# A change to a kernel

A Trainium2 kernel in raw Bass. Each change is traced through the code before it is run; then its result is given, and at the end why.

## The inputs

From the reference program:

~~~python
D_MODEL = 1024
BATCH = 1
SEQ = 512
DEPTH = 1
D_MIX = D_MODEL
D_LRU = D_MIX // 2
D_CONV = D_MIX - D_LRU
LRU_HEADS = 8
LRU_HEAD_DIM = D_LRU // LRU_HEADS
LRU_CONV_WIDTH = 4
LRU_C = 8.0
LRU_A_MIN = 0.9
LRU_A_MAX = 0.999
CONV_GROUPS = 8
CONV_GROUP_DIM = D_CONV // CONV_GROUPS
CONF_KERNEL = 31
PEER_HEADS = 8
PEER_N_KEYS = 128
PEER_N_EXPERTS = PEER_N_KEYS ** 2
PEER_D_QUERY = 256
PEER_HALF = PEER_D_QUERY // 2
PEER_TOPK = 16
PEER_BLOCK = 128
EPS = 1e-6
DEPTH_2 = 2
N_A_LAYERS = DEPTH_2 // 2
N_B_LAYERS = DEPTH_2 - N_A_LAYERS
MEM_TOKENS = 256
D_FF = 2816
HEAD_DIM = 64
MEM_HEADS = 4
MEM_WIDTH = MEM_HEADS * HEAD_DIM
MLSTM_HEADS = 4
MLSTM_HEAD_DIM = 192
MLSTM_WIDTH = MLSTM_HEADS * MLSTM_HEAD_DIM
MLSTM_CHUNK = 128
CONV_WIDTH = 4
DILATED_GROUPS = ((128, 1), (512, 4), (2048, 16))
HEADS_PER_GROUP = 4
N_DIL_HEADS = HEADS_PER_GROUP * len(DILATED_GROUPS)
DIL_WIDTH = N_DIL_HEADS * HEAD_DIM
A_IN_WIDTH = 4 * MLSTM_WIDTH + 2 * MLSTM_HEADS + MEM_WIDTH
def setup_inputs(seed=0):
    out = dict(first_inputs(seed))
    for name, value in second_inputs(seed + 1).items():
        if name != "x":
            out[name + "_2"] = value
    return out
def setup_inputs(seed=0):
    import zlib
    import numpy as np
    out = dict(_drawn_inputs(seed))
    spreads = {}
    factors = {'lru_b_rg': 6.167,
     'lru_b_ig': 5.49,
     'beta_lru': 3.066,
     'beta_conv': 2.846,
     'ffn1_norm_2': 4.884,
     'ffn2_norm_2': 5.554,
     'mix_norm_2': 4.38,
     'mem_norm_2': 8.0,
     'mem_q_norm_2': 8.0,
     'mem_k_norm_2': 8.0,
     'a_h_norm_2': 5.69,
     'b_q_norm_2': 8.0,
     'kv_norm_2': 8.0,
     'kv_k_norm_2': 8.0,
     'rel_bias_2': 3.005}
    for name, (base, spread) in spreads.items():
        noise = np.random.default_rng([zlib.crc32(name.encode()), seed]).standard_normal(out[name].shape)
        drawn = base * np.exp(spread * noise) if base else spread * noise
        out[name] = __import__('jax').numpy.asarray(drawn.astype(out[name].dtype))
    for name, factor in factors.items():
        out[name] = (out[name] * factor).astype(out[name].dtype)
    return out
~~~

## The kernel

This version passes the check below. Parts that the changes do not touch are left out, as marked.

~~~python
# ... lines 1 to 3 stand in the diff
from concourse import mybir
FP = mybir.dt.float32
FR = mybir.dt.float32r
BF = mybir.dt.bfloat16
U32 = mybir.dt.uint32
ALU = mybir.AluOpType
ACT = mybir.ActivationFunctionType
AX = mybir.AxisListType.X
P = 128
T = 512
D = 1024
DC = D // P
TT = T // P
EPS = 1e-6
# ... lines 18 to 20 left out
CONF_TAPS, CONF_LEFT = 31, 15
HEADS, KEYS, TOPK = 8, 128, 16
HP = 2 * HEADS
# ... lines 24 to 26 left out
FC = FF // P
MEM_T, MEM_HEADS, HD = 256, 4, 64
LAYERS = 2
ATT_SCALE = HD ** -0.5
ML_HEADS, ML_HD = 4, 192
ML_W = ML_HEADS * ML_HD
ML_CHUNKS = ML_W // P
ML_TAPS = 4
DIL_HEADS, DIL_PER_GROUP = 12, 4
DIL_W = DIL_HEADS * HD
# ... lines 37 to 57 left out
IDENT, ONES, BLOCK, COUNT = 0, P, 2 * P, 3 * P
CONST_COLUMNS = 4 * P
TOEP = T + P
class Machine:
    def __init__(self, nc, ctx):
        self.nc, self.ctx = nc, ctx
        self.x = self.tensor("residual", DC, T)
        self.n_hi = self.tensor("normed_high", DC, T, dt=FR)
        self.n_lo = self.tensor("normed_low", DC, T, dt=FR)
# ... lines 67 to 69 left out
        self.sum = self.tensor("residual_squares", T)
        self.square = self.tensor("square", 2, T)
        self.const = self.tensor("constants", CONST_COLUMNS)
        self.vec = self.tensor("vectors", VEC_COLUMNS)
        self.banks = ctx.enter_context(nc.psum_tensor("banks", [P, 8, T], FP))
        self.bank = [self.banks[:, b, :] for b in range(8)]
# ... lines 76 to 79 left out
        self.low = self.sem("panels_low")
# ... lines 81 to 102 left out
class Space:
    def __init__(self, m, ctx, name, floats):
        self.m, self.floats, self.at = m, floats, 0
        m.spaces += 1
        self.region = m.tensor(f"{name}_space{m.spaces}", floats, ctx=ctx)
    def cut(self, at, *dims):
        n = int(np.prod(dims))
        assert at + n <= self.floats, (at, dims)
        flat = self.region[:, at:at + n]
        if len(dims) == 1:
            return flat
        if len(dims) == 2:
            return flat.rearrange("p (a b) -> p a b", a=dims[0])
        return flat.rearrange("p (a b c) -> p a b c", a=dims[0], b=dims[1])
    def take(self, *dims):
        view = self.cut(self.at, *dims)
        self.at += int(np.prod(dims))
        return view
class Scratch:
    def __init__(self, space, at):
        self.space, self.at = space, at
# ... lines 124 to 127 left out
        self.sem, self.base = m.sem(name), m.reached[name] if name in m.reached else 0
# ... lines 129 to 131 left out
        self.sem, self.n = sem, 0
    def step(self, eng, ins):
        ins.then_inc(self.sem, 1)
        self.n += 1
        eng.wait_ge(self.sem, self.n)
# ... lines 137 to 142 left out
def load_panel(m, sp, p, s, source, width=PANEL):
    sp.wait_ge(m.low, low_count(p - SLOTS))
    sp.dma_start(m.ring[:, s, 0:width], source).then_inc(m.loaded[s], 16)
def split_high(m, act, p, s, width=PANEL):
    turn, k = p
    act.wait_ge(m.loaded[s], turn * 16 + 16)
    act.wait_ge(m.half_used, turn * SLOTS + used_count(k - PARTS))
    m.nc.scalar.activation(m.w_hi[:, s % PARTS, 0:HALF], m.ring[:, s, 0:HALF], ACT.Copy).then_inc(m.half_high, 1)
    act.wait_ge(m.used, turn * SLOTS + used_count(k - PARTS))
    m.nc.scalar.activation(m.w_hi[:, s % PARTS, HALF:width], m.ring[:, s, HALF:width], ACT.Copy).then_inc(m.high, 1)
def split_next(m, act, turn, s, width=PANEL):
# ... lines 154 to 164 left out
def split_low_panel(m, pool, p, s, width=PANEL):
    for ready, done, at in ((m.half_high, m.half_low, slice(0, HALF)), (m.high, m.low, slice(HALF, width))):
        pool.wait_ge(ready, p + 1)
        m.nc.gpsimd.tensor_tensor(m.w_lo[:, s % PARTS, at], m.ring[:, s, at], m.w_hi[:, s % PARTS, at].bitcast(FP),
                                  ALU.subtract).then_inc(done, 1)
def part_products(m, pe, at, out, s, chunks, hi, lo, first, last, ready=None):
    half = HALF // P
    pe.wait_ge(m.half_low, at)
    for c in range(chunks):
        if c == half:
            pe.wait_ge(m.low, at)
# ... lines 176 to 179 left out
        m.nc.tensor.matmul(out, w_hi, hi(c), start=(first and c == 0), stop=False)
        m.nc.tensor.matmul(out, w_hi, lo(c), start=False, stop=False)
        ins = m.nc.tensor.matmul(out, w_lo, hi(c), start=False, stop=(last and c == chunks - 1))
# ... lines 183 to 185 left out
def n_hi(m, tokens=slice(0, T)):
    return lambda c: m.n_hi[:, c, tokens]
def n_lo(m, tokens=slice(0, T)):
# ... lines 189 to 196 left out
def panel_products(m, pe, n, tokens=slice(0, T), source=None):
    first, fill0 = m.panels, m.fills // SLOTS
    width = tokens.stop - tokens.start
    hi, lo = source or (n_hi(m, tokens), n_lo(m, tokens))
# ... lines 201 to 211 left out
def start(m, io, ahead):
# ... lines 213 to 215 left out
    with nc.Block() as block:
        @block.sync
        def _(sp):
            sp.dma_start(m.const[:, :], io["constants"]).then_inc(loaded, 16)
# ... lines 220 to 222 left out
            sp.sem_inc(m.low, SLOTS)
# ... lines 224 to 243 left out
def rms(m, src, dst, gain, chunks, width, scratch=None, residual=False):
# ... lines 245 to 252 left out
    with ExitStack() as ctx:
        space = scratch or Space(m, ctx, "norm", 10 * width)
        sq, out = space.cut(0, 4, width), space.cut(0, 8, width)
        root, inv = space.cut(8 * width, width), space.cut(9 * width, width)
        with nc.Block() as block:
            @block.scalar
            def _(act):
                for c in range(0 if residual else chunks):
                    if c >= 4:
                        act.wait_ge(summed.sem, summed.base + c - 3)
                    nc.scalar.activation(sq[:, c % 4, :], src(c), ACT.Square).then_inc(squared.sem, 1)
# ... lines 264 to 268 left out
                elif residual:
                    for c in range(chunks):
                        act.wait_ge(scaled.sem, scaled.base + c + 1)
                        nc.scalar.activation(out[:, c, :], src(c), ACT.Square).then_inc(high.sem, 1)
# ... lines 273 to 303 left out
def input_high(m, act, chunks, value, dst, scaled, high):
    for c in range(chunks):
        act.wait_ge(scaled.sem, scaled.base + c + 1)
        m.nc.scalar.activation(m.n_hi[:, dst + c, :], value(c), ACT.Copy).then_inc(high.sem, 1)
# ... lines 308 to 331 left out
class NextInput:
    def __init__(self, m, gain, hi, lo):
        self.m, self.gain, self.hi, self.lo = m, gain, hi, lo
# ... lines 335 to 339 left out
    def split_high(self, act, c):
        act.wait_ge(self.fresh.sem, self.fresh.base + c + 1)
        self.m.nc.scalar.activation(self.hi(c), self.m.x[:, c, :], ACT.Copy, scale=self.gain(c)).then_inc(self.high.sem, 1)
# ... lines 343 to 391 left out
        space = Space(m, ctx, "hybrid", 29904)
# ... lines 393 to 396 left out
def hybrid_branches(m, io, space, ahead):
    nc = m.nc
    C4 = LRU_C4
    take = space.take
# ... lines 401 to 410 left out
    inv = take(2 * C4, T)
# ... lines 412 to 430 left out
    V = m.v
    with nc.Block() as block:
# ... lines 433 to 465 left out
        def _(act):
# ... lines 467 to 471 left out
            for j in range(4 * C4):
                dst, func, left = kinds[j // C4]
# ... lines 474 to 479 left out
            for j in range(4 * C4):
                gate, way, c = j // (2 * C4), j // C4 % 2, j % C4
                act.wait_ge(gate_done, j + 1)
                dst = tanh if gate == 0 else gate_i
                bias = V("b_rg" if gate == 0 else "b_ig", way * C4 + c)
# ... lines 485 to 500 left out
        def _(dve):
# ... lines 502 to 521 left out
            for tap in range(LRU_TAPS):
                for c in range(C4):
                    src, w = x_pad[:, c, tap:tap + T], V("lru_w", tap * C4 + c)
# ... lines 525 to 560 left out
            for tap in range(CONF_TAPS):
                src, w = glu_pad[:, c, tap:tap + T], V("conf_w", c * CONF_TAPS + tap)
# ... lines 563 to 611 left out
GATHERED = 128
DENSE = T - GATHERED
COPIES = P // GATHERED
PICKS = HEADS * TOPK // COPIES
# ... lines 616 to 621 left out
SPREAD_T = 64
# ... lines 623 to 632 left out
def route(m, io, found):
# ... lines 634 to 639 left out
    s_done = m.sem("route_scores_done")
# ... lines 641 to 644 left out
    with ExitStack() as ctx:
        space = Space(m, ctx, "route", 26112 - SLOTS * GATHERED)
        take = space.take
# ... lines 648 to 654 left out
        top = take(HP, TOPK)
# ... lines 656 to 765 left out
def spread_gates(m, io, found, picked):
# ... lines 767 to 773 left out
    PAIR = 2
# ... lines 775 to 783 left out
    turned = m.sem("spread_turned")
# ... lines 785 to 787 left out
    G = io["gates"].rearrange("g p t n -> p g t n")
    with ExitStack() as ctx:
        space = Space(m, ctx, "spread", 2 * KEYS * SPREAD_T + 2 * DENSE + SLOTS * DENSE + TT * HEADS + KEYS)
# ... lines 791 to 808 left out
        with nc.Block() as block:
            @block.vector
            def _(dve):
# ... lines 812 to 824 left out
                for k in range(COPIES):
                    place, slots = slice(k * GATHERED, (k + 1) * GATHERED), slice(k * PICKS, (k + 1) * PICKS)
# ... lines 827 to 861 left out
            def _(pe):
# ... lines 863 to 870 left out
                with pe.Fori(0, U // SLOTS) as i:
                    for s in range(SLOTS):
# ... lines 873 to 875 left out
                        for b in range(BATCHES):
                            k = s * BATCHES + b
                            h, place = b // PAIR, b % PAIR
# ... lines 879 to 891 left out
            def _(act):
# ... lines 893 to 898 left out
                def turn(i, r):
                    act.wait_ge(gate_stored[r], i * 16 + 16)
                    for s in range(SLOTS):
                        activate(m, act, buffers, i * 2 + (turn0 + r), s, turn0 - U0 // SLOTS, activated, stored)
                        for b in range(BATCHES):
                            k = s * BATCHES + b
                            act.wait_ge(done, i * (2 * SLOTS * BATCHES) + (r * SLOTS * BATCHES + k + 2 * PAIR + 1))
                            out = stage[r][:, :, k * BATCH:(k + 1) * BATCH]
                            nc.scalar.activation(out.rearrange("p a t -> p t a"),
                                                 m.bank[4 + b][:, :].rearrange("p (t a) -> p t a", t=BATCH),
                                                 ACT.Copy).then_inc(evac, 1)
# ... lines 910 to 915 left out
            def _(sp):
                def turn(i, r):
                    for s in range(SLOTS):
                        k = r * SLOTS + s
                        load_panel(m, sp, i * (2 * SLOTS) + (first + SLOTS + k), s,
                                   panel(io["experts"], i * (2 * SLOTS) + (U0 + SLOTS + k)))
                        sp.wait_ge(activated, i * (2 * SLOTS) + (U0 + k + 1))
                        sp.dma_start(panel(io["parked"], i * (2 * SLOTS) + (U0 + k), DENSE), buffers[:, s, :])\
                          .then_inc(stored[s], 16)
                    sp.wait_ge(evac, i * (2 * SLOTS * BATCHES) + (r + 1) * SLOTS * BATCHES + BATCHES)
                    sp.dma_start(G[:, :, bass.ds(i * 2 + r, 1), :].rearrange("p g o n -> p (g o) n"),
                                 stage[r].rearrange("p (g j) t -> p g (j t)", g=EXPERT_GROUPS))\
                      .then_inc(gate_stored[r], 16)
# ... lines 929 to 967 left out
        self.turned = m.sem("picked_turned")
# ... lines 969 to 1006 left out
def parked_experts(m, io, picked):
# ... lines 1008 to 1013 left out
    N = PARKED * E
# ... lines 1015 to 1017 left out
    H = E // 2
    product = m.sem("parked_products")
    high = m.sem("parked_high")
    gated = m.sem("parked_gated")
    with ExitStack() as ctx:
        space = Space(m, ctx, "parked", 2 * E * DENSE + (2 + SLOTS) * DENSE)
# ... lines 1024 to 1027 left out
        hi = [m.tensor(f"parked_high{h}", E, DENSE, dt=FR, ctx=ctx) for h in range(2)]
        lo = [m.tensor(f"parked_low{h}", E, DENSE, dt=FR, ctx=ctx) for h in range(2)]
# ... lines 1030 to 1045 left out
        with nc.Block() as block:
            @block.sync
            def _(sp):
                def fetch(g, half):
                    sp.wait_ge(gated, g * E + (E if half else H))
                    places = slice(half * H * SPREAD_T, (half + 1) * H * SPREAD_T)
# ... lines 1052 to 1058 left out
                def group(g, ahead):
# ... lines 1060 to 1095 left out
            def _(pe):
# ... lines 1097 to 1102 left out
                def group(g, h):
# ... lines 1104 to 1113 left out
            def _(dve):
                def add(g, c):
# ... lines 1116 to 1138 left out
                for g in range(PARKED):
                    for c in range(E):
                        if g < PARKED - 1:
                            if c % H == 0:
                                dve.wait_ge(fetched[c // H], 32 * (g + 2))
# ... lines 1144 to 1152 left out
def experts(m, io, picked, ahead):
# ... lines 1154 to 1161 left out
    product = m.sem("expert_products")
    high = m.sem("expert_high")
    gated = m.sem("expert_gated")
    with ExitStack() as ctx:
        space = Space(m, ctx, "experts", E * DENSE + (SLOTS + 2) * DENSE)
# ... lines 1167 to 1169 left out
        hi = m.tensor("expert_high", E, DENSE, dt=FR, ctx=ctx)
        lo = m.tensor("expert_low", E, DENSE, dt=FR, ctx=ctx)
# ... lines 1172 to 1181 left out
        with nc.Block() as block:
# ... lines 1183 to 1208 left out
            def _(pe):
                def group(g, last):
# ... lines 1211 to 1233 left out
            def _(act):
# ... lines 1235 to 1241 left out
                for g in range(GROUPS):
                    for k in range(2 * E):
# ... lines 1244 to 1252 left out
                        if 1 <= k <= E:
                            act.wait_ge(product, g * E + k)
                            nc.scalar.activation(hi[:, k - 1, :], tmp[:, (k - 1) % 2, :], ACT.Copy).then_inc(high, 1)
# ... lines 1256 to 1264 left out
            def _(dve):
# ... lines 1266 to 1280 left out
                for g in range(GROUPS):
# ... lines 1282 to 1289 left out
                    for c in range(E):
# ... lines 1291 to 1293 left out
                        nc.vector.tensor_tensor(tmp[:, c % 2, :].rearrange("p (n t) -> p n t", t=SPREAD_T),
                                                buffers[:, c % SLOTS, :].rearrange("p (n t) -> p n t", t=SPREAD_T),
                                                by_token[:, :, c, :], ALU.mult).then_inc(product, 1)
# ... lines 1297 to 1327 left out
class NormedScale:
# ... lines 1329 to 1335 left out
        for bank, total in ((m.bank[6], m.sum[:, :]), (m.bank[7], m.square[:, 0, :])):
            m.nc.tensor.matmul(bank[:, :], m.const[:, ONES:ONES + P], total, start=True, stop=True)\
                .then_inc(self.summed.sem, 1)
    def root(self, act):
# ... lines 1340 to 1344 left out
        m.nc.scalar.activation(m.sum[:, :], m.sum[:, :], ACT.Sqrt).then_inc(self.rooted.sem, 1)
    def inverse(self, dve):
        m, vec, order = self.m, self.m.nc.vector, self.m.vector_order
# ... lines 1348 to 1359 left out
def swiglu(m, gate_w, up_w, down_w, ahead, source, scale=RowScale, then=None, in_place=False):
# ... lines 1361 to 1367 left out
    product = Count(m, "hidden_product", 2 * FC)
# ... lines 1369 to 1373 left out
    INSIDE = DC if in_place else 0
    with ExitStack() as ctx:
        sg = m.square
        hi = m.tensor(f"hidden_high{run}", FC - INSIDE, T, dt=FR, ctx=ctx)
        lo = m.tensor(f"hidden_low{run}", FC - INSIDE, T, dt=FR, ctx=ctx)
        at = lambda t, f: t[:, bass.ds(f, 1), :].rearrange("p o t -> p (o t)")
        def place(f):
            return (m.n_hi[:, f, :], m.n_lo[:, f, :]) if f < INSIDE else (hi[:, f - INSIDE, :], lo[:, f - INSIDE, :])
        with nc.Block() as block:
# ... lines 1383 to 1405 left out
            def _(pe):
# ... lines 1407 to 1409 left out
                with pe.Fori(0, 2) as i:
                    for k in range(DOWN // 2):
# ... lines 1412 to 1416 left out
                        part_products(m, pe, i * (DOWN // 2) + low_count(down + k), m.bank[b][:, :], k % SLOTS,
                                      DOWN_WIDTHS[part] // P, lambda c: place(part * 8 + c)[0],
                                      lambda c: place(part * 8 + c)[1], part == 0, part == 2).then_inc(m.used, 1)
# ... lines 1420 to 1438 left out
            def _(dve):
                def hidden(i, v, hi_at, lo_at):
# ... lines 1441 to 1444 left out
                    nc.vector.tensor_tensor(tile, m.bank[2 * v][:, :], m.sum[:, :], ALU.mult).then_inc(scaled.sem, 1)
# ... lines 1446 to 1449 left out
                    nc.vector.tensor_tensor(tile, tile, m.bank[2 * v + 1][:, :], ALU.mult).then_inc(product.sem, 1)
                    dve.wait_ge(product.sem, f * 2 + (product.base + 1))
                    dve.sem_inc(m.bank_free[2 * v + 1], 1)
                    nc.vector.tensor_tensor(tile, tile, m.sum[:, :], ALU.mult).then_inc(product.sem, 1)
                    dve.wait_ge(product.sem, f * 2 + (product.base + 2))
                    nc.vector.tensor_copy(hi_at, tile).then_inc(high.sem, 1)
                    dve.wait_ge(high.sem, f + (high.base + 1))
                    nc.vector.tensor_tensor(lo_at, tile, hi_at.bitcast(FP), ALU.subtract).then_inc(ready.sem, 1)
# ... lines 1458 to 1482 left out
def head_rms(m, src, dst, gain, chunks, width, scratch):
# ... lines 1484 to 1490 left out
    with nc.Block() as block:
        @block.scalar
        def _(act):
# ... lines 1494 to 1497 left out
            for c in range(chunks):
                if c >= 4:
                    act.wait_ge(scaled.sem, scaled.base + c - 3)
                nc.scalar.activation(sq[:, c % 4, :], src(c), ACT.Square).then_inc(squared.sem, 1)
# ... lines 1502 to 1519 left out
def memory_keys_values(m, io, contexts):
    nc = m.nc
    kept = [Space(m, ctx, "memory", 4 * MEM_T) for ctx in reversed(contexts)][::-1]
    keys = [space.take(2, MEM_T) for space in kept]
    values = [space.take(2, MEM_T) for space in kept]
# ... lines 1525 to 1528 left out
    read = m.sem("memory_read")
    with ExitStack() as own:
        scratch = Space(m, own, "memory_norm", 10 * MEM_T)
        space = Space(m, own, "memory_inputs", (1 + LAYERS) * DC * MEM_T + LAYERS * DC * 2 * MEM_HEADS * HD)
        mem = space.take(DC, MEM_T)
        normed = [space.take(DC, MEM_T) for _ in range(LAYERS)]
        w = [space.take(DC, 2 * MEM_HEADS * HD) for _ in range(LAYERS)]
# ... lines 1536 to 1542 left out
        rms(m, lambda c: mem[:, c, :], lambda c: normed[0][:, c, :], lambda c: m.v("mem_g", c), DC, MEM_T, scratch)
        inv = scratch.cut(9 * MEM_T, MEM_T)
        with nc.Block() as block:
            @block.vector
            def _(dve):
                for c in range(DC):
                    nc.vector.scalar_tensor_tensor(out=normed[1][:, c, :], in0=mem[:, c, :], scalar=m.v("mem_g", DC + c),
                                                   in1=inv, op0=ALU.mult, op1=ALU.mult).then_inc(again, 1)
            @block.tensor
            def _(pe):
                for i in range(LAYERS):
# ... lines 1554 to 1556 left out
                    for j in range(4):
                        if i:
                            pe.wait_ge(read, j + 1)
# ... lines 1560 to 1567 left out
            def _(act):
                for k in range(4 * LAYERS):
                    i, j = divmod(k, 4)
                    act.wait_ge(done, k + 1)
                    dst = keys[i][:, j, :] if j < 2 else values[i][:, j - 2, :]
                    nc.scalar.activation(dst, m.bank[4 + j][:, 0:MEM_T], ACT.Copy).then_inc(read, 1)
        head_rms(m, lambda c: keys[c // 2][:, c % 2, :], lambda c: keys[c // 2][:, c % 2, :],
                 lambda c: m.v("mem_k", c // 2), 2 * LAYERS, MEM_T, scratch)
    return list(zip(keys, values))
class Head:
    def __init__(self, q, k, value, span, bias, group, chunk, off):
        self.q, self.k, self.value, self.span = q, k, value, span
        self.bias, self.group, self.chunk, self.off = bias, group, chunk, off
def memory_heads(q, memory, first_group, first_chunk):
    keys, values = memory
    heads = []
    for h in range(MEM_HEADS):
        c, off = h // 2, HD * (h % 2)
        heads.append(Head(q=lambda t, c=c, off=off: q[off:off + HD, c, t * P:(t + 1) * P],
                          k=lambda a, b, c=c, off=off: keys[off:off + HD, c, a * P:b * P],
                          value=lambda s, h=h: values[:, s, h * HD:(h + 1) * HD],
                          span=lambda t: (0, MEM_T // P), bias=None, group=first_group + h,
                          chunk=first_chunk + c, off=off))
    return heads
# ... lines 1592 to 1601 stand in the diff
    top_ready = Count(m, "att_top_ready", TT)
    exp_done = Count(m, "att_exp_done", TT)
    p_ready = Count(m, "att_weights_ready", N)
    turned = Count(m, "att_weights_turned", N)
    pt_ready = Count(m, "att_turned_read", N)
    v_done = Count(m, "att_values_done", N // 2)
    v_high = Count(m, "att_values_high", N // 2)
    v_read = Count(m, "att_values_read", N // 2)
    members = [[h for h in range(H) if heads[h].group == g] for g in range(groups)]
# ... lines 1611 to 1616 stand in the diff
            def product(t, h):
                head, g = heads[h], t * H + h
                lo, hi = head.span(t)
                pair = g // 2
                out = m.bank[6 + pair % 2][head.off:head.off + HD, 0:P]
                pe.wait_ge(pt_ready.sem, pt_ready.base + g + 1)
                if head.off == 0 and pair >= 2:
                    pe.wait_ge(v_read.sem, v_read.base + pair - 1)
                for j in range(lo, hi):
                    ins = nc.tensor.matmul(out, head.value(j), pt[:, g % 4, (j - lo) * P:(j - lo + 1) * P],
# ... lines 1627 to 1724 stand in the diff
def turn_values(m, pe, act, values_t, values, chunks, turned, read):
    for j in range(chunks):
        bank = m.bank[4 + j % 4]
        if pe:
            if j >= 4:
                pe.wait_ge(read, j - 3)
            for t in range(TT):
                ins = m.nc.tensor.transpose(bank[:, t * P:(t + 1) * P], values_t[:, j, t * P:(t + 1) * P],
                                            m.const[:, IDENT:IDENT + P])
            ins.then_inc(turned, 1)
        else:
            act.wait_ge(turned, j + 1)
            m.nc.scalar.activation(values[:, :, j * P:(j + 1) * P], bank[:, :].rearrange("p (t a) -> p t a", t=TT),
                                   ACT.Copy).then_inc(read, 1)
def mlstm_cell(m, io, memory, space, ahead):
    nc = m.nc
    take = space.take
    PAD = T + 4
    QK = 2 * ML_CHUNKS
# ... lines 1744 to 1749 left out
    values = take(TT, ML_W)
# ... lines 1751 to 1758 left out
    dn = take(T)
# ... lines 1760 to 1766 left out
    v_read = m.sem("ml_values_read")
# ... lines 1768 to 1772 left out
    with nc.Block() as block:
# ... lines 1774 to 1782 left out
        def _(pe):
# ... lines 1784 to 1786 left out
            turn_values(m, pe, None, values_t, values, C, v_turned, v_read)
        @block.scalar
        def _(act):
# ... lines 1790 to 1806 left out
            nc.scalar.activation(l_row, l_row, ACT.Ln, bias=1.0).then_inc(lnf, 1)
# ... lines 1808 to 1811 left out
        def _(dve):
# ... lines 1813 to 1816 left out
            for j in range(IN):
# ... lines 1818 to 1832 left out
                if j < QK:
                    for tap in range(ML_TAPS):
                        src, tapw = pq[:, j, tap:tap + T], m.v("a_conv", tap * QK + j)
# ... lines 1836 to 1850 left out
            vec.tensor_tensor(g_row, b_row, m_row, ALU.add).then_inc(sums, 1)
# ... lines 1852 to 1855 left out
    scores = m.sem("ml_scores_done")
    negated = m.sem("ml_negated")
    exps = m.sem("ml_exp_done")
# ... lines 1859 to 1866 left out
    with nc.Block() as block:
        @block.tensor
        def _(pe):
# ... lines 1870 to 1873 left out
            for h in range(ML_HEADS):
# ... lines 1875 to 1878 left out
                for sb in range(TT):
# ... lines 1880 to 1883 left out
                    ins.then_inc(scores, 1)
# ... lines 1885 to 1896 left out
        def _(act):
# ... lines 1898 to 1900 left out
            for h in range(ML_HEADS):
                act.wait_ge(negated, h + 1)
                for sb in range(TT):
                    bias = ccol[:, sb, h:h + 1]
# ... lines 1905 to 1907 left out
                    ins.then_inc(exps, 1)
                act.wait_ge(summed, h + 1)
                nc.scalar.activation(dn, DEN[:, :], ACT.Abs).then_inc(absd, 1)
        @block.vector
        def _(dve):
            order, vec = m.vector_order, nc.vector
            for h in range(ML_HEADS):
                dve.wait_ge(spread, h + 1)
                order.step(dve, vec.tensor_scalar(neg_m, NUM[0][:, :], -1.0, None, ALU.mult))
                vec.tensor_tensor(diag, neg_m.rearrange("p (s t) -> p s t", s=TT),
                                  mask.unsqueeze(1).to_broadcast([P, TT, P]), ALU.add).then_inc(negated, 1)
                for sb in range(TT):
                    n = T - sb * P
                    dve.wait_ge(exps, h * TT + sb + 1)
                    dve.wait_ge(scores, h * TT + sb + 1)
# ... lines 1923 to 1937 left out
    with nc.Block() as block:
# ... lines 1939 to 1956 left out
        def _(dve):
            order, vec = m.vector_order, nc.vector
            for h in range(ML_HEADS):
                dve.wait_ge(rooted, h + 1)
                order.step(dve, vec.reciprocal(root[:, h, :], root[:, h, :]))
# ... lines 1962 to 1974 left out
    space.at = values_at
    attention(m, memory_heads(qm, memory, 0, C), MEM_HEADS, space)
def shared_keys_values(m, io, ahead, kept, source, then):
    nc = m.nc
    K6 = DIL_W // P
    N = 2 * K6
    first = m.panels
    keys, values = kept.take(K6, T), kept.take(TT, DIL_W)
# ... lines 1983 to 1985 left out
    v_read = m.sem("kv_values_read")
    with ExitStack() as own:
        space = Space(m, own, "kv", 8 * T)
        values_t = space.cut(0, K6, T)
        with nc.Block() as block:
# ... lines 1991 to 1997 left out
            def _(pe):
# ... lines 1999 to 2001 left out
                turn_values(m, pe, None, values_t, values, K6, v_turned, v_read)
            @block.scalar
            def _(act):
# ... lines 2005 to 2009 left out
                turn_values(m, None, act, values_t, values, K6, v_turned, v_read)
            @block.vector
            def _(dve):
                dve.sem_inc(then.fresh.sem, DC)
                scale.inverse(dve)
                for j in range(N):
                    out = keys[:, j, :] if j < K6 else values_t[:, j - K6, :]
                    dve.wait_ge(m.used, used_count(first + j))
                    m.vector_order.step(dve, nc.vector.tensor_tensor(out, m.bank[j % 4][:, :], m.sum[:, :], ALU.mult))
                    dve.sem_inc(m.bank_free[j % 4], 1)
                    dve.sem_inc(evac, 1)
                    if j < DC:
                        then.split_low(dve, j)
        m.panels += N
        m.fills += N
        head_rms(m, lambda c: keys[:, c, :], lambda c: keys[:, c, :], lambda c: m.v("kv_k"), K6, T, space)
# ... lines 2026 to 2039 stand in the diff
    K = BUCKETS + len(DILATIONS)
    first = m.panels
    side = m.sem("dil_side_loaded")
    line_done = m.sem("dil_line_products")
    line_read = m.sem("dil_line_read")
    line_stored = m.sem("dil_line_stored")
    spread = m.sem("dil_bias_spread")
    scratch = io["bias_lines"]
    scale = RowScale(m)
    with nc.Block() as block:
        @block.sync
        def _(sp):
            sp.dma_start(hot[0:K, :], io["second"][0:K, SECOND_HOT:SECOND_COLUMNS]).then_inc(side, 16)
# ... lines 2053 to 2055 left out
        def _(pe):
            pe.wait_ge(side, 32)
            for j in range(2):
                nc.tensor.matmul(m.bank[4 + j][0:DIL_HEADS, 0:TOEP // 2], table[0:K, :],
                                 hot[0:K, j * TOEP // 2:(j + 1) * TOEP // 2], start=True, stop=True)\
# ... lines 2061 to 2064 left out
        def _(act):
            for j in range(2):
                act.wait_ge(line_done, j + 1)
                nc.scalar.activation(line[0:DIL_HEADS, j * TOEP // 2:(j + 1) * TOEP // 2],
                                     m.bank[4 + j][0:DIL_HEADS, 0:TOEP // 2], ACT.Copy).then_inc(line_read, 1)
            scale.root(act)
            for j in range(DC):
                split_next(m, act, first // SLOTS + j // SLOTS, j % SLOTS)
        @block.vector
        def _(dve):
            scale.inverse(dve)
            for j in range(DC):
                dve.wait_ge(m.used, used_count(first + j))
                nc.vector.tensor_tensor(q[:, j, :], m.bank[j % 4][:, :], m.sum[:, :], ALU.mult)\
                  .then_inc(m.bank_free[j % 4], 1)
        @block.gpsimd
        def _(pool):
            pool.wait_ge(line_read, 2)
            pool.dma_start(scratch, line[0:DIL_HEADS, :].unsqueeze(1).to_broadcast([DIL_HEADS, P, TOEP]))\
                .then_inc(line_stored, 16)
# ... lines 2085 to 2091 stand in the diff
    m.fills += DC
    gain = lambda c: m.v("b_q") if c < K6 else m.v("mem_q", 1)
    head_rms(m, lambda c: q[:, c, :], lambda c: q[:, c, :], gain, DC, T, Scratch(space, space.at))
    heads = []
    for h in range(DIL_HEADS):
        c, off, g = h // 2, HD * (h % 2), h // DIL_PER_GROUP
        span = (lambda t: (max(t - 1, 0), t + 1)) if g == 0 else (lambda t: (0, t + 1))
        heads.append(Head(
# ... lines 2100 to 2106 stand in the diff
def swiglu_ahead(io, which, layer):
    return [(panel(io[f"ffn{which}_{('gate', 'up')[s % 2]}"], layer * FC + s // 2), PANEL) for s in range(SLOTS)]
def first_block(m, io, ahead):
    norm_x(m, "mix_g")
    hybrid_mixer(m, io, panels_ahead(io["w_q"]))
    norm_x(m, "ffn_g")
    product_key_experts(m, io, ahead)
def product_key_experts(m, io, ahead):
    with ExitStack() as kept:
        picked = Picked(m, kept)
        with ExitStack() as ctx:
            found = m.tensor("found_experts", TT, 3 * HEADS * TOPK, ctx=ctx)
            route(m, io, found)
            spread_gates(m, io, found, picked)
        picked.open_rows(m, kept)
# ... lines 2122 to 2125 left out
def own_input(m):
    return n_hi(m), n_lo(m)
def other_input(m, ctx, name):
    hi = m.tensor(f"{name}_high", DC, T, dt=FR, ctx=ctx)
    lo = m.tensor(f"{name}_low", DC, T, dt=FR, ctx=ctx)
    return lambda c: hi[:, c, :], lambda c: lo[:, c, :]
# ... lines 2132 to 2134 left out
def second_block(m, io):
    feed_forward(m, io, 1, 0, panels_ahead(io["a_w_in"]), source=own_input(m), scale=NormedScale,
                 then=NextInput(m, next_gain(m, "mix2_g"), *own_input(m)))
    with ExitStack() as both:
        with ExitStack() as first:
            memory = memory_keys_values(m, io, (first, both))
            with ExitStack() as ctx:
                mlstm_cell(m, io, memory[0], Space(m, ctx, "mlstm", 27888), panels_ahead(io["a_w_out"]))
# ... lines 2143 to 2147 left out
def dilated_half(m, io, memory):
    with ExitStack() as ctx:
        kept = Space(m, ctx, "shared", DIL_W // P * T + TT * DIL_W)
        with ExitStack() as inner:
# ... lines 2152 to 2155 left out
            shared = shared_keys_values(m, io, swiglu_ahead(io, 1, 1), kept, source,
# ... lines 2157 to 2159 left out
        dilated_layer(m, io, shared, memory)
# ... lines 2161 to 2175 left out
def constants():
    c = np.zeros((P, CONST_COLUMNS), np.float32)
    c[:, IDENT:IDENT + P] = np.eye(P)
# ... lines 2179 to 2208 left out
    for name, key in (("mix_g", "mix_norm_g"), ("ffn_g", "ffn_norm_g"), ("final_g", "final_norm_g"),
                      ("ffn1_g", "ffn1_norm_2"), ("ffn2_g", "ffn2_norm_2"), ("mix2_g", "mix_norm_2"),
                      ("mem_g", "mem_norm_2"), ("kv_g", "kv_norm_2"), ("lru_w", "lru_conv_w"),
                      ("lru_b", "lru_conv_b"), ("b_rg", "lru_b_rg"), ("b_ig", "lru_b_ig"),
                      ("lam", "lru_lambda"), ("conf_b", "conf_conv_b"), ("conf_g", "conf_norm_g"),
                      ("conf_nb", "conf_norm_b"), ("beta_lru", "beta_lru"), ("beta_conv", "beta_conv"),
# ... lines 2215 to 2217 left out
    for name, key in (("mem_q", "mem_q_norm_2"), ("mem_k", "mem_k_norm_2"), ("b_q", "b_q_norm_2"),
                      ("kv_k", "kv_k_norm_2")):
# ... lines 2220 to 2229 left out
        for gate, key in enumerate(("lru_w_rg", "lru_w_ig")):
# ... lines 2231 to 2243 left out
    for which in (1, 2):
# ... lines 2245 to 2264 left out
def build(nc, shapes):
# ... lines 2266 to 2269 left out
    io["gates"] = nc.dram_tensor("expert_gates", (EXPERT_GROUPS, P, DENSE // SPREAD_T, EXPERT_GROUP * SPREAD_T), FP).ap()
    io["parked"] = nc.dram_tensor("parked_activations", (PARKED * EXPERT_GROUP, P, DENSE), FP).ap()
    io["bias_lines"] = nc.dram_tensor("dilated_bias_lines", (DIL_HEADS, P, TOEP), FP).ap()
# ... lines 2273 to 2282 left out
~~~

## The check

Each version is built for the chip and then run in the instruction-level simulator with its race detector on. The run must end, and the outputs must be finite and agree with the reference within bounds. A version can fail by a data race, a semaphore race, a deadlock, NaN or inf, wrong values, a read of memory that it has not written, or a refusal by the build. The simulator fills memory that was never written with NaN and refuses most reads of bytes that still belong to an earlier tile.

## Change 1, to the kernel above

~~~diff
--- before.py
+++ after.py
@@ -1,3 +1,4 @@
+import itertools
 from contextlib import ExitStack
 import concourse.bass as bass
 import numpy as np
@@ -1592,10 +1593,13 @@
 def attention(m, heads, groups, space):
     nc = m.nc
     H = len(heads)
-    s = space.take(H, T)
+    wide = lambda t: [(heads[h].span(t)[1] - heads[h].span(t)[0]) * P for h in range(H)]
+    widest = lambda t: max(range(t % 2, TT, 2), key=lambda u: sum(wide(u)))
+    places = [[0] + list(itertools.accumulate(wide(widest(t)))) for t in range(TT)]
+    kept = [space.take(places[w][-1]) for w in range(2)]
     pt = space.take(4, T)
-    top, negtop = space.take(H), space.take(groups)
-    den, inv = space.take(H), space.take(groups)
+    top, negtop = space.take(2, H), space.take(2, groups)
+    den, inv = space.take(2, H), space.take(2, groups)
     N = TT * H
     s_done = Count(m, "att_scores_done", N)
     s_read = Count(m, "att_scores_read", N)
@@ -1611,6 +1615,8 @@
     shared = [g for g in range(groups) if len(members[g]) > 1]
     for g in shared:
         assert members[g] == [g + len(shared) * i for i in range(len(members[g]))]
+    def scores(t, h):
+        return kept[t % 2][:, places[t][h]:places[t][h] + wide(t)[h]]
     with nc.Block() as block:
         @block.tensor
         def _(pe):
@@ -1627,98 +1633,125 @@
                                            start=(j == lo), stop=(j == hi - 1))
                 if head.off:
                     ins.then_inc(v_done.sem, 1)
-            for t in range(TT):
+            def score(t, h):
+                head, g = heads[h], t * H + h
+                lo, hi = head.span(t)
+                if g >= 4:
+                    pe.wait_ge(s_read.sem, s_read.base + g - 3)
+                nc.tensor.matmul(m.bank[g % 4][:, 0:(hi - lo) * P], head.q(t), head.k(lo, hi),
+                                 start=True, stop=True).then_inc(s_done.sem, 1)
+            def turn(t, h):
+                g = t * H + h
+                pe.wait_ge(p_ready.sem, p_ready.base + g + 1)
+                if g >= 2:
+                    pe.wait_ge(pt_ready.sem, pt_ready.base + g - 1)
+                row = scores(t, h)
+                for j in range(wide(t)[h] // P):
+                    ins = nc.tensor.transpose(m.bank[4 + g % 2][:, j * P:(j + 1) * P], row[:, j * P:(j + 1) * P],
+                                              m.const[:, IDENT:IDENT + P])
+                ins.then_inc(turned.sem, 1)
+                if h:
+                    product(t, h - 1)
+                if h == H - 1:
+                    product(t, h)
+            for h in range(H):
+                score(0, h)
+            for t in range(TT + 1):
                 for h in range(H):
-                    head, g = heads[h], t * H + h
-                    lo, hi = head.span(t)
-                    if g >= 4:
-                        pe.wait_ge(s_read.sem, s_read.base + g - 3)
-                    nc.tensor.matmul(m.bank[g % 4][:, 0:(hi - lo) * P], head.q(t), head.k(lo, hi),
-                                     start=True, stop=True).then_inc(s_done.sem, 1)
-                for h in range(H):
-                    head, g = heads[h], t * H + h
-                    lo, hi = head.span(t)
-                    pe.wait_ge(p_ready.sem, p_ready.base + g + 1)
-                    if g >= 2:
-                        pe.wait_ge(pt_ready.sem, pt_ready.base + g - 1)
-                    for j in range(hi - lo):
-                        ins = nc.tensor.transpose(m.bank[4 + g % 2][:, j * P:(j + 1) * P],
-                                                  s[:, h, j * P:(j + 1) * P], m.const[:, IDENT:IDENT + P])
-                    ins.then_inc(turned.sem, 1)
-                    if h:
-                        product(t, h - 1)
-                product(t, H - 1)
+                    if t >= 1:
+                        turn(t - 1, h)
+                    if t + 1 < TT:
+                        score(t + 1, h)
         @block.vector
         def _(dve):
             order = m.vector_order
-            for t in range(TT):
-                for h in range(H):
-                    head, g = heads[h], t * H + h
-                    lo, hi = head.span(t)
-                    dst, src = s[:, h, 0:(hi - lo) * P], m.bank[g % 4][:, 0:(hi - lo) * P]
-                    dve.wait_ge(s_done.sem, s_done.base + g + 1)
-                    if t:
-                        dve.wait_ge(turned.sem, turned.base + g - H + 1)
-                    if head.bias is None:
-                        ins = nc.vector.tensor_scalar(dst, src, ATT_SCALE, None, ALU.mult)
-                    else:
-                        ins = nc.vector.scalar_tensor_tensor(out=dst, in0=src, scalar=ATT_SCALE, in1=head.bias(t),
-                                                             op0=ALU.mult, op1=ALU.add)
-                    ins.then_inc(s_read.sem, 1)
+            G, S = len(shared), len(members[0])
+            def read(t, h):
+                head, g = heads[h], t * H + h
+                src = m.bank[g % 4][:, 0:wide(t)[h]]
+                dve.wait_ge(s_done.sem, s_done.base + g + 1)
+                if t >= 2:
+                    dve.wait_ge(turned.sem, turned.base + g - 2 * H + 1)
+                if head.bias is None:
+                    ins = nc.vector.tensor_scalar(scores(t, h), src, ATT_SCALE, None, ALU.mult)
+                else:
+                    ins = nc.vector.scalar_tensor_tensor(out=scores(t, h), in0=src, scalar=ATT_SCALE, in1=head.bias(t),
+                                                         op0=ALU.mult, op1=ALU.add)
+                ins.then_inc(s_read.sem, 1)
+            def tops(t):
+                tp, ng = top[:, t % 2, :], negtop[:, t % 2, :]
                 dve.wait_ge(s_read.sem, s_read.base + (t + 1) * H)
                 for h in range(H):
-                    lo, hi = heads[h].span(t)
-                    ins = nc.vector.reduce_max(top[:, h:h + 1], s[:, h, 0:(hi - lo) * P], AX)
+                    ins = nc.vector.reduce_max(tp[:, h:h + 1], scores(t, h), AX)
                 order.step(dve, ins)
-                G, S = len(shared), len(members[0])
                 if G:
                     for i in range(1, S):
-                        order.step(dve, nc.vector.tensor_tensor(top[:, 0:G], top[:, 0:G], top[:, i * G:(i + 1) * G], ALU.max))
-                    nc.vector.tensor_scalar(negtop[:, 0:G], top[:, 0:G], -1.0, None, ALU.mult)
-                order.step(dve, nc.vector.tensor_scalar(negtop[:, G:groups], top[:, H - groups + G:H], -1.0, None, ALU.mult))
+                        order.step(dve, nc.vector.tensor_tensor(tp[:, 0:G], tp[:, 0:G], tp[:, i * G:(i + 1) * G], ALU.max))
+                    nc.vector.tensor_scalar(ng[:, 0:G], tp[:, 0:G], -1.0, None, ALU.mult)
+                order.step(dve, nc.vector.tensor_scalar(ng[:, G:groups], tp[:, H - groups + G:H], -1.0, None, ALU.mult))
                 dve.sem_inc(top_ready.sem, 1)
+            def weigh(t):
+                dn, iv = den[:, t % 2, :], inv[:, t % 2, :]
                 dve.wait_ge(exp_done.sem, exp_done.base + t + 1)
                 if G:
                     for i in range(1, S):
-                        order.step(dve, nc.vector.tensor_tensor(den[:, 0:G], den[:, 0:G], den[:, i * G:(i + 1) * G], ALU.add))
-                    nc.vector.reciprocal(inv[:, 0:G], den[:, 0:G])
-                order.step(dve, nc.vector.reciprocal(inv[:, G:groups], den[:, H - groups + G:H]))
+                        order.step(dve, nc.vector.tensor_tensor(dn[:, 0:G], dn[:, 0:G], dn[:, i * G:(i + 1) * G], ALU.add))
+                    nc.vector.reciprocal(iv[:, 0:G], dn[:, 0:G])
+                order.step(dve, nc.vector.reciprocal(iv[:, G:groups], dn[:, H - groups + G:H]))
                 for h in range(H):
-                    lo, hi = heads[h].span(t)
-                    w = s[:, h, 0:(hi - lo) * P]
-                    nc.vector.tensor_scalar(w, w, inv[:, heads[h].group:heads[h].group + 1], None, ALU.mult)\
-                      .then_inc(p_ready.sem, 1)
-                for h in range(1, H, 2):
-                    pair = (t * H + h) // 2
-                    place = slice(t * P, (t + 1) * P)
-                    dve.wait_ge(v_high.sem, v_high.base + pair + 1)
-                    nc.vector.tensor_tensor(m.n_lo[:, heads[h].chunk, place], m.bank[6 + pair % 2][:, 0:P],
-                                            m.n_hi[:, heads[h].chunk, place].bitcast(FP), ALU.subtract)\
-                      .then_inc(v_read.sem, 1)
+                    w, g = scores(t, h), heads[h].group
+                    nc.vector.tensor_scalar(w, w, iv[:, g:g + 1], None, ALU.mult).then_inc(p_ready.sem, 1)
+            def low(t, h):
+                pair = (t * H + h) // 2
+                place = slice(t * P, (t + 1) * P)
+                dve.wait_ge(v_high.sem, v_high.base + pair + 1)
+                nc.vector.tensor_tensor(m.n_lo[:, heads[h].chunk, place], m.bank[6 + pair % 2][:, 0:P],
+                                        m.n_hi[:, heads[h].chunk, place].bitcast(FP), ALU.subtract)\
+                  .then_inc(v_read.sem, 1)
+            for h in range(H):
+                read(0, h)
+            tops(0)
+            for t in range(TT + 1):
+                for h in range(H):
+                    if t + 1 < TT:
+                        read(t + 1, h)
+                    if t >= 1 and h % 2 and h > 1:
+                        low(t - 1, h - 2)
+                if t >= 1:
+                    low(t - 1, H - 1)
+                if t + 1 < TT:
+                    tops(t + 1)
+                if t < TT:
+                    weigh(t)
         @block.scalar
         def _(act):
-            def values(act, t, h):
+            def exps(t):
+                act.wait_ge(top_ready.sem, top_ready.base + t + 1)
+                for h in range(H):
+                    w, g = scores(t, h), heads[h].group
+                    ins = nc.scalar.activation(w, w, ACT.Exp, bias=negtop[:, t % 2, g:g + 1],
+                                               accum_out=den[:, t % 2, h:h + 1])
+                ins.then_inc(exp_done.sem, 1)
+            def values(t, h):
                 pair = (t * H + h) // 2
                 act.wait_ge(v_done.sem, v_done.base + pair + 1)
                 nc.scalar.activation(m.n_hi[:, heads[h].chunk, t * P:(t + 1) * P], m.bank[6 + pair % 2][:, 0:P],
                                      ACT.Copy).then_inc(v_high.sem, 1)
-            for t in range(TT):
-                act.wait_ge(top_ready.sem, top_ready.base + t + 1)
+            exps(0)
+            for t in range(TT + 1):
                 for h in range(H):
-                    lo, hi = heads[h].span(t)
-                    w = s[:, h, 0:(hi - lo) * P]
-                    ins = nc.scalar.activation(w, w, ACT.Exp, bias=negtop[:, heads[h].group:heads[h].group + 1],
-                                               accum_out=den[:, h:h + 1])
-                ins.then_inc(exp_done.sem, 1)
-                for h in range(H):
-                    head, g = heads[h], t * H + h
-                    lo, hi = head.span(t)
-                    act.wait_ge(turned.sem, turned.base + g + 1)
-                    nc.scalar.activation(pt[:, g % 4, 0:(hi - lo) * P], m.bank[4 + g % 2][:, 0:(hi - lo) * P], ACT.Copy)\
-                      .then_inc(pt_ready.sem, 1)
-                    if h % 2 and h > 1:
-                        values(act, t, h - 2)
-                values(act, t, H - 1)
+                    if t >= 1:
+                        g = (t - 1) * H + h
+                        act.wait_ge(turned.sem, turned.base + g + 1)
+                        n = wide(t - 1)[h]
+                        nc.scalar.activation(pt[:, g % 4, 0:n], m.bank[4 + g % 2][:, 0:n], ACT.Copy)\
+                          .then_inc(pt_ready.sem, 1)
+                        if h % 2 and h > 1:
+                            values(t - 1, h - 2)
+                if t >= 1:
+                    values(t - 1, H - 1)
+                if t + 1 < TT:
+                    exps(t + 1)
 SECOND_SEL, SECOND_MASK = 0, ML_HEADS * P
 SECOND_HOT = SECOND_MASK + P
 SECOND_COLUMNS = SECOND_HOT + TOEP
@@ -2026,14 +2059,14 @@
     return keys, values
 def dilated_layer(m, io, shared, memory):
     with ExitStack() as ctx:
-        space = Space(m, ctx, "dilated", (DC + DIL_HEADS) * T + (DIL_HEADS + MEM_HEADS) * T + 4 * T + 64)
+        space = Space(m, ctx, "dilated", 22624)
         dilated_attention(m, io, shared, memory, space, panels_ahead(io["b_w_out"]))
 def dilated_attention(m, io, shared, memory, space, ahead):
     nc = m.nc
     K6 = DIL_W // P
     keys, values = shared
     q = space.take(DC, T)
-    bias = space.take(DIL_HEADS, T)
+    bias = [space.take(2 * P if h < DIL_PER_GROUP else T) for h in range(DIL_HEADS)]
     hot = space.cut(space.at, TOEP)
     line = space.cut(space.at + TOEP, TOEP)
     table = space.cut(space.at + 2 * TOEP, DIL_HEADS)
@@ -2085,7 +2118,8 @@
             split_low(m, pool, DC)
             pool.wait_ge(line_stored, 16)
             for h in range(DIL_HEADS):
-                pool.dma_start(bias[:, h, :], bass.AP(scratch.tensor, h * P * TOEP + P - 1, [[TOEP - 1, P], [1, T]]))\
+                n = 2 * P if h < DIL_PER_GROUP else T
+                pool.dma_start(bias[h], bass.AP(scratch.tensor, h * P * TOEP + P - 1 + T - n, [[TOEP - 1, P], [1, n]]))\
                     .then_inc(spread, 16)
             pool.wait_ge(spread, 16 * DIL_HEADS)
     m.panels += DC
@@ -2100,7 +2134,7 @@
             q=lambda t, c=c, off=off: q[off:off + HD, c, t * P:(t + 1) * P],
             k=lambda a, b, c=c, off=off: keys[off:off + HD, c, a * P:b * P],
             value=lambda s, h=h: values[:, s, h * HD:(h + 1) * HD], span=span,
-            bias=lambda t, h=h, span=span: bias[:, h, (TT - 1 - t + span(t)[0]) * P:T],
+            bias=lambda t, h=h, span=span: bias[h][:, (span(t)[0] - t - 1) * P:],
             group=h % DIL_PER_GROUP, chunk=c, off=off))
     heads += memory_heads(q[:, K6:DC, :], memory, DIL_PER_GROUP, K6)
     attention(m, heads, DIL_PER_GROUP + MEM_HEADS, space)
~~~

### Trace

Step 1. Hunks in order.
- `import itertools`: a name.
- Attention head: `s` (H by T) becomes `kept[0]`, `kept[1]` with offsets `places`; `top`, `negtop`, `den`, `inv` become two-deep.
- `scores(t, h)`: view of `kept[t % 2]`.
- PE: `score`, `turn` interleaved; banks 0-3, 4-5, 6-7; waits on `s_read`, `p_ready`, `pt_ready`.
- DVE: `read`, `tops`, `weigh`, `low`; scores of t+1 are read before t is weighed.
- ACT: `exps` one block ahead, then copies and `values`.
- `dilated_layer`: space 22624.
- `bias`: list of views, 256 or 512 wide.
- Bias DMA: source offset gains `T - n`, count n.
- Head bias: negative slice start.

Step 2. Do the places fit, and do t and t+2 agree? With the dilated heads, H = 16. Group 0 spans are 128 wide at t=0 and 256 afterwards; the other eight dilated heads are (t+1)*128; memory heads are 256. For even t, `widest` is 2: 4*256 + 8*384 + 4*256 = 5120. For odd t it is 3: 1024 + 4096 + 1024 = 6144. `places[0]` equals `places[2]` and `places[1]` equals `places[3]`, and every width at t=0 or t=1 is no larger than its slot. No head spills into a neighbour. All readers use `wide(t)[h]`, exactly what `read` writes, so stale tails are never touched.

Step 3. Space in floats: q 8*512 = 4096; bias 4*256 + 8*512 = 5120; scores 11264; pt 2048; top and den 32 each; negtop and inv 2*8 each, together 96. The sum is 22624, equal to the constant, so the assert in `cut` holds. `hot`, `line` and `table` start at 9216 and end at 9216 + 1292.

Growth over the old 20544 is 2080 floats. The dilated phase holds shared 3072 + 3072 = 6144, one memory space 1024, and 22624: 29792. The mlstm phase of the passing code holds 27888 plus two memory spaces of 1024: 29936. The new peak lies below that, provided the `first` stack is closed by then; those lines are left out.

For mlstm, H = 4 and each head is 256 wide: two areas of 1024, the same 2048 as before; small buffers grow from 16 to 32 floats from `values_at`. Where qm lies is left out; values alone is 3072 and other takes follow, so the bound is not a concern.

Step 4. Bias contents. The old column c read line offset P-1 + c. The new offset P-1 + T - n + c is old column 256 + c for n = 256. The old slice began at `(TT-1-t+span0)*P` and ended at T, the last (t+1-span0)*P columns. The new start `(span0-t-1)*P` is minus that length. For group 0 at t=3: -256 on a 256-wide view, column 0, old column 256; the old formula gives (3-3+2)*128 = 256. For the others at t=3: -512, column 0. At t=0: -128 in both, the old start being 384. Values agree, if the access pattern normalises a negative start as NumPy does; the indexing is described as NumPy-like. The last element read for a row remains P-1 + T-1 from the row's skewed start, so there is no new overrun. The pool waits `16 * DIL_HEADS`, still twelve DMAs.

Step 5. Can the score slot be overwritten early? `read(2, h)` writes the slot of (0, h) and waits `turned.base + g - 2*H + 1`, which is h+1. `turned` is incremented on the last transpose of `turn(0, h)`, and TensorE matmuls complete in program order. ACT's exponent and DVE's weighting of (0, h) precede that transpose through `exp_done` and `p_ready`. At t=3, h=15: 63 - 32 + 1 = 32, the last head of t=1. The reuse is ordered.

Step 6. Two-deep statistics. `negtop[t%2]` is read by `exps(t)` and rewritten by `tops(t+2)`. DVE issues `weigh(t)` in trip t and `tops(t+2)` in trip t+1, and `weigh(t)` waits `exp_done` t+1. That closes it. `den[t%2]` is rewritten by `exps(t+2)`, which waits `top_ready` t+3; that increment follows `weigh(t)`, whose last reciprocal is stepped through `order.step`. With a single copy, `exps(1)` would overlap `weigh(0)`; here they have different rows. `top` and `inv` belong to DVE alone, and the readers follow a stepped instruction. The last reduction is stepped before the maxima are combined, with the earlier ones ahead of it in the strict FIFO. With G = 0 (mlstm) the slices become `ng[:, 0:4]` and `tp[:, 0:4]`, non-empty.

Step 7. Deadlock, start. PE runs score(0, 0..15), then in trip 0 score(1, 0..15), g=16..31, each waiting `s_read` g-3. DVE runs read(0,*), tops(0), read(1,*), tops(1), then weigh(0), which needs `exp_done` 1. ACT's exps(0) waits `top_ready` 1, given by tops(0); exps(1) waits 2, given by tops(1). No circle so far.

Step 8. Middle trip, t=1. PE alternates turn(0,h), score(2,h). turn(0,0) needs `p_ready` 1 from weigh(0). turn(0,5) runs product(0,4), pair 2, which needs `v_read` 1, that is low(0,1). DVE issues low(0,1) after read(2,3), needing score(2,3) and turn(0,3), both earlier on PE. low(0,1) needs `v_high` 1; ACT issues values(0,1) after its copy for h=3, needing `turned` 4, and `v_done` 1 from product(0,1), issued in turn(0,2). All are earlier.

At h=15: product(0,14), pair 7, needs `v_read` 6, low(0,11), issued after read(2,13). product(0,15) waits pt_ready 16; ACT copies on turned 16 without any later demand. Then score(2,15), read(2,15), low(0,13), low(0,15), tops(2), weigh(1). ACT's values(0,15) precedes exps(2), and tops(2) waits only on DVE's own reads. turn(1,0) waits for p_ready 17, given by weigh(1), whose exps(1) ran in trip 0.

Step 9. End. In trip 3 DVE has no read and no tops; it issues low(2,*) and weigh(3), with `exp_done` 4 from exps(3) at ACT's trip 2. Trip 4 performs turn(3,*), copies, values and low(3,*). Every (t,h) is turned once, so totals remain N, N/2 and TT as declared in `Count`. H=4 follows the same pattern: product(1,0), pair 2, needs `v_read` 1, low(0,1), already issued.

Step 10. PSUM and pt. Score bank g%4 is rewritten after `s_read` g-3, meaning head g-4 was read. Bank 4+g%2 is rewritten after `pt_ready` g-1, meaning copy g-2 finished. pt[g%4] is overwritten after `turned` g+1, which follows product g-4 on PE. Banks 6 and 7 are rewritten only after `v_read` of pair-2; values precedes low by `v_high`, so ACT and DVE never share that bank at once. The Trainium skill's page on PSUM asks for guarding by bank and quadrant; each of these guards covers whole banks.

Step 11. Operands. `negtop[:, t % 2, g:g+1]` and `iv[:, g:g+1]` are per-partition [P, 1] scalars, legal for both engines. DVE reads only one PSUM tensor in `read`, its bias coming from SBUF. All starts are 4-byte aligned.

Step 12. No printed line leads to a failure. The riskiest new access is `read(t, h)` overwriting `scores(t-2, h)`, closed by `dve.wait_ge(turned.sem, turned.base + g - 2 * H + 1)`. Remaining doubt sits with the negative slice and the hidden total of SBUF; the change is expected to pass.

Verdict before the run: it passes the check (chance of passing: 87 in 100).

### Result

The version passed the check. It also gave the right result on a Trainium2 chip.

## Why change 1 passed

A near version failed with a data race:

~~~text
RaceCondition: Single-core race (core 0)
WRITE(dilated_space15) without proper synchronization with prior op READ(dilated_space15) which is PE instruction #14934, but this WRITE is only synchronized with PE instructions through #14933.
Prior Instruction I-17512 :  PE Matmult wait:S[att_weights_ready]>=18 out=[dt.float32@banks_set+2560:[[4096, 128], [1, 128]]] in=[dt.float32@constants_set:[[512, 128], [1, 128]], dt.float32@dilated_space15_set+9344:[[22624, 128], [1, 128]]] start_tensor_calc=True stop_tensor_calc=True is_transpose=True tile_size=(128, 128) tile_position=(0, 0)  update:S[att_weights_turned]++1
[cut]
~~~

From that version to this one:

~~~diff
--- before.py
+++ after.py
@@ -1595,6 +1595,7 @@
     H = len(heads)
     wide = lambda t: [(heads[h].span(t)[1] - heads[h].span(t)[0]) * P for h in range(H)]
-    places = [[0] + list(itertools.accumulate(wide(t))) for t in range(TT)]
-    kept = [space.take(max(places[t][-1] for t in range(w, TT, 2))) for w in range(2)]
+    widest = lambda t: max(range(t % 2, TT, 2), key=lambda u: sum(wide(u)))
+    places = [[0] + list(itertools.accumulate(wide(widest(t)))) for t in range(TT)]
+    kept = [space.take(places[w][-1]) for w in range(2)]
     pt = space.take(4, T)
     top, negtop = space.take(2, H), space.take(2, groups)
@@ -1616,5 +1617,5 @@
         assert members[g] == [g + len(shared) * i for i in range(len(members[g]))]
     def scores(t, h):
-        return kept[t % 2][:, places[t][h]:places[t][h + 1]]
+        return kept[t % 2][:, places[t][h]:places[t][h] + wide(t)[h]]
     with nc.Block() as block:
         @block.tensor
~~~

The riskiest point is `read(t, h)` writing scores into `kept[t % 2]` while PE may still be transposing block t-2. Its guard counts heads: `dve.wait_ge(turned.sem, turned.base + g - 2 * H + 1)` covers block t-2 only through head h. That suffices only if head h occupies no bytes of a later head of block t-2.

The line `places = [[0] + list(itertools.accumulate(wide(widest(t)))) for t in range(TT)]` guarantees it: blocks of one parity share offsets, and `scores` cuts the width inside each slot.

The near version accumulated `wide(t)` itself. At t=0 head 1 began at 128; at t=2 head 0 spanned 0 to 256. `kept[0]` starts at 4096 + 5120 = 9216, so the message's 9344 is head 1 of t=0, in bank 5 (2560 = 5*512). Its wait of 18 fits g=1 with a base of 16, the mLSTM attention's 4*4 increments.

The unnamed write is likely `read(2, 0)`. It waits for one turned head and for `score(2, 0)`, which PE issues just before the transpose of (0, 1). That fits #14933 against #14934. The deciding rule, a wait that covers the earlier block only through head h needs head h to occupy no bytes of a later head of that block, comes from the code; the message shows the missing order.

The trace in hindsight. Steps 2 and 5 decided it together: equal places within a parity, then the `turned` wait of h+1. The recounts hold: 5120, 6144, 22624, growth 2080, 29792 against 29936, and the waits 1, 6, 17 and 32.

Step 3 rested partly on left-out lines, namely the closing of `first` and the room after `values_at`; step 4 assumed that a negative slice start is normalised. The build and the correct values, in the simulator and on a chip, settle these doubts.

To carry over. When two live blocks become packed, variable-width areas reused by parity, check that a wait counted per head still protects every byte that the head writes: if it covers the earlier block only through head h, head h must occupy no bytes of a later head of that block, which offsets that agree between the blocks that share an area, with each width cut inside its slot, guarantee here.
